# A change to a kernel

A Trainium2 kernel in Tile. Each change is traced through the code before it is run; then its result is given, and at the end why.

## The inputs

From the reference program:

~~~python
D_MODEL = 1024
BATCH = 1
SEQ = 2048
DEPTH = 1
CHUNK = 64
N_LEFT_CHUNKS = 8
A_HEADS = 8
A_HEAD_DIM = 64
A_WIDTH = A_HEADS * A_HEAD_DIM
REL_CLIP = 128
R_HEADS = 8
R_KEY_DIM = 64
R_VAL_DIM = 128
R_QK_WIDTH = R_HEADS * R_KEY_DIM
R_V_WIDTH = R_HEADS * R_VAL_DIM
ROPE_BASE = 10000.0
NORM_EPS = 1e-6
GN_EPS = 1e-5
NEG_INF = -1e30
IN_SPLITS = (A_WIDTH, A_WIDTH, A_WIDTH, A_WIDTH, R_QK_WIDTH, R_QK_WIDTH, R_V_WIDTH, R_V_WIDTH, D_MODEL, D_MODEL)
IN_WIDTH = 4 * A_WIDTH + 2 * R_QK_WIDTH + 2 * R_V_WIDTH + 2 * D_MODEL
kernel_name = "hybrid_chunk_attn_retention_gated"
_drawn_inputs = setup_inputs
def setup_inputs(seed: int = 0) -> dict:
    key = jax.random.key(seed)
    ks = jax.random.split(key, 10)
    x = jax.random.normal(ks[0], (BATCH, SEQ, D_MODEL), jnp.float32)
    norm_gain = 1.0 + 0.01 * jax.random.normal(ks[1], (DEPTH, D_MODEL), jnp.float32)
    w_in = jax.random.normal(ks[2], (DEPTH, D_MODEL, IN_WIDTH), jnp.float32) * D_MODEL ** -0.5
    rel_bias = 0.5 * jax.random.normal(ks[3], (DEPTH, A_HEADS, 2 * REL_CLIP + 1), jnp.float32)
    gn_gain = 1.0 + 0.01 * jax.random.normal(ks[4], (DEPTH, R_V_WIDTH), jnp.float32)
    w_out_attn = jax.random.normal(ks[5], (DEPTH, A_WIDTH, D_MODEL), jnp.float32) * A_WIDTH ** -0.5
    w_out_ret = jax.random.normal(ks[6], (DEPTH, R_V_WIDTH, D_MODEL), jnp.float32) * R_V_WIDTH ** -0.5
    w_out = jax.random.normal(ks[7], (DEPTH, D_MODEL, D_MODEL), jnp.float32) * D_MODEL ** -0.5
    final_gain = 1.0 + 0.01 * jax.random.normal(ks[8], (D_MODEL,), jnp.float32)
    return {"x": x, "norm_gain": norm_gain, "w_in": w_in, "rel_bias": rel_bias,
            "gn_gain": gn_gain, "w_out_attn": w_out_attn, "w_out_ret": w_out_ret,
            "w_out": w_out, "final_gain": final_gain}
def setup_inputs(seed=0):
    import zlib
    import numpy as np
    out = dict(_drawn_inputs(seed))
    spreads = {}
    factors = {'norm_gain': 7.951, 'rel_bias': 5.108, 'gn_gain': 8.0, 'final_gain': 5.996}
    for name, (base, spread) in spreads.items():
        noise = np.random.default_rng([zlib.crc32(name.encode()), seed]).standard_normal(out[name].shape)
        drawn = base * np.exp(spread * noise) if base else spread * noise
        out[name] = __import__('jax').numpy.asarray(drawn.astype(out[name].dtype))
    for name, factor in factors.items():
        out[name] = (out[name] * factor).astype(out[name].dtype)
    return out
~~~

## The kernel

This version passes the check below. Parts that the changes do not touch are left out, as marked.

~~~python
from collections import deque
from contextlib import ExitStack
import numpy as np
import concourse.bass as bass
import concourse.tile as tile
from concourse import mybir
from concourse._compat import with_exitstack
from concourse.masks import make_identity
F32 = mybir.dt.float32
F32R = mybir.dt.float32r
BF16 = mybir.dt.bfloat16
I32 = mybir.dt.int32
AF = mybir.ActivationFunctionType
ALU = mybir.AluOpType
AX = mybir.AxisListType
PSUM = bass.MemoryType.PSUM
DRAM = bass.MemoryType.DRAM
P = 128
SEQ = 2048
DM = 1024
CHUNK = 64
HEADS = 8
HD = 64
DV = 128
B = 512
NB = SEQ // B
T = 256
WIN = 640
ROPE_BASE = 10000.0
NORM_EPS = 1e-6
GN_EPS = 1e-5
MASK = 1e30
RSQRT_MAGIC = 1597463007.0
C_QA, C_KA, C_VA, C_GA = 0, 512, 1024, 1536
C_QR, C_KR, C_VR, C_GR = 2048, 2560, 3072, 4096
C_MA, C_MR = 5120, 6144
AHEAD = 3
PARTS = 8
RAWS = 3
SUMS = 4
CS = 6
E_PROJ = 21
E_ATT = 14
E_RET = 19
E_MRG = 20
PR_BUFS = 4
ATT_FILLS = (1.0, 1.25)
RET_FILLS = (2.7, 3.3)
TR_LATER = 16
KR_LATER = 30
YR_FROM = 2
YR_EVERY = 2
ONE = 31
# ... lines 54 to 72 left out
):
    nc = tc.nc
    gammas = [1.0 - 2.0 ** (-5.0 - h) for h in range(HEADS)]
    const = ctx.enter_context(tc.tile_pool(name="const", bufs=1))
    res = ctx.enter_context(tc.tile_pool(name="res", bufs=1))
    wp = ctx.enter_context(tc.tile_pool(name="wp", bufs=1))
    small = ctx.enter_context(tc.tile_pool(name="small", bufs=4))
    ps_acc = ctx.enter_context(tc.tile_pool(name="ps_acc", bufs=4, space=PSUM))
    dram = ctx.enter_context(tc.tile_pool(name="dram", bufs=1, space=DRAM))
    phase = [None]
    epool, xpool = [None], [None]
    def r32(ap):
        return ap.bitcast(F32)
    def ACC(name):
        return ps_acc.tile([P, 512], F32, tag="acc", name=name)
    def C(name, dt=F32):
        return wp.tile([P, 512], dt, tag="c", bufs=CS, name=name)
    def E(name, dt=F32, shape=(P, 512)):
        return epool[0].tile(list(shape), dt, tag="e", name=name)
    def TR(name):
        return xpool[0].tile([P, 512], F32, tag="tr", name=name)
    def D(name, shape, dt=F32):
        return dram.tile(list(shape), dt, name=name)
    def open_phase(name, e_bufs, tr_bufs=0):
        st = ExitStack()
        phase[0] = st
        epool[0] = st.enter_context(tc.tile_pool(name=f"e_{name}", bufs=e_bufs, reuse_waits="tile"))
        if tr_bufs:
            xpool[0] = st.enter_context(
                tc.tile_pool(name=f"tr_{name}", bufs=tr_bufs, space=PSUM, reuse_waits="tile")
            )
        return st
    class Ordered:
        def __init__(self, engine):
            self.engine = engine
        def __getattr__(self, name):
            op = getattr(self.engine, name)
            def call(*a, **k):
                return tc.keep_in_program_order(op(*a, **k))
            return call
    pe, act, dve, pool = Ordered(nc.tensor), nc.scalar, nc.vector, nc.gpsimd
    dma = nc.sync.dma_start
    ident = const.tile([P, P], F32, name="ident")
    make_identity(nc, ident)
    ng = const.tile([P, 8], F32, name="ng")
    nc.scalar.dma_start(ng, norm_gain.rearrange("o (k p) -> p (o k)", p=P))
    gn = const.tile([P, HEADS], F32, name="gn")
    nc.scalar.dma_start(gn, gn_gain.rearrange("o (k p) -> p (o k)", p=P))
    kdec = const.tile([P, 4, 8], F32, name="kdec")
    nc.scalar.dma_start(kdec, kdecay.rearrange("p (a b) -> p a b", a=4))
    NOH = 2 * ONE + 1
    ohr = const.tile([P, NOH + 32], F32R, name="ohr")
    flip = const.tile([P, P], F32, name="flip")
    nc.scalar.dma_start(flip, onehot[:, NOH + 32:NOH + 32 + P])
    R = [
        [res.tile([P, 4, B], F32R, tag=f"r{m}{n}", name=f"r{m}{n}") for n in range(2)]
# ... lines 129 to 150 left out
    def rsqrt(v, y, tmp, hv):
# ... lines 152 to 161 left out
        for _ in range(3):
            dve.tensor_tensor(tmp, y, y, ALU.mult)
            dve.tensor_tensor(tmp, tmp, hv, ALU.mult)
            dve.scalar_tensor_tensor(y, tmp, 1.5, y, ALU.add, ALU.mult)
    def split(dst_h, dst_l, src, eng=None):
        act.copy(dst_h, src)
        (eng or dve).tensor_tensor(dst_l, src, r32(dst_h), ALU.subtract)
    PRODUCTS = [(0, "b11", "x"), (4, "t2", "y"), (5, "t3", "v"), (1, "b21", "x"),
                (3, "t1", "z"), (2, "t4", "w"), (6, "b22", "z")]
    def to_parts(m, k, t, eng=None):
        split(R[m][0][:, k, :], R[m][1][:, k, :], t, eng)
    steps = [0]
# ... lines 174 to 176 left out
    hooks = {}
    def later(n, fn):
        deferred.append((steps[0] + n, len(deferred), fn))
        deferred.sort(key=lambda e: e[0])
    class Chunk:
        def __init__(self, job, c):
            self.job, self.c = job, c
            self.raw, self.parts, self.b = None, {}, None
            self.ps, self.started, self.done = {}, set(), set()
        def load(self):
            self.raw = []
            for j in range(self.job.kh):
                raw = wp.tile([P, 4, T], F32, tag="raw", bufs=RAWS, name=f"raw_{self.job.name}_{self.c}_{j}")
                dma(raw, self.job.stream(self.c, j))
                self.raw.append(raw)
        def half(self, j, c):
            return self.raw[j][:, :, c * P:(c + 1) * P]
        def make(self, key, src, eng):
            name = f"{self.job.name}_{self.c}_{key}"
            ws = [wp.tile([P, 4, P], F32R, tag="p", bufs=PARTS, name=f"w{i}_{name}") for i in "hl"]
            split(ws[0], ws[1], src, eng)
            self.parts[key] = ws
        def matmuls(self, o, ws, rs, start, stop):
            for k in range(4):
                mm = lambda a, b, first, last: pe.matmul(
                    o, a[:, k, :], b[:, k, :], start=first, stop=last, skip_group_check=True
                )
                mm(ws[0], rs[0], start and k == 0, False)
                mm(ws[0], rs[1], False, False)
                mm(ws[1], rs[0], False, stop and k == 3)
                if k < 3:
                    yield
        def bank(self, name):
            if name not in self.ps:
                self.ps[name] = ACC(f"ps_{self.job.name}_{self.c}_{name}")
            return self.ps[name]
    class Strassen(Chunk):
        def prepare(self, n):
            key = PRODUCTS[n][1]
            if self.b is None and (key[0] == "t" or not self.job.front):
                self.b = {f"b{j + 1}{c + 1}": self.half(j, c) for j in range(2) for c in range(2)}
                for dst, one, two in (("t1", "b12", "b11"), ("t2", "b22", "t1"), ("t3", "b12", "b22"), ("t4", "b21", "t2")):
                    t = wp.tile([P, 4, P], F32, tag="t", bufs=SUMS, name=f"{dst}_{self.job.name}_{self.c}")
                    pool.tensor_tensor(t, self.b[one], self.b[two], ALU.subtract)
                    self.b[dst] = t
            src = self.b[key] if key[0] == "t" else self.half(int(key[1]) - 1, int(key[2]) - 1)
            self.make(n, src, pool if n in self.job.lo_pool else dve)
        def product(self, n):
            job = self.job
            m, _, bank = PRODUCTS[n]
            o = self.bank(bank)
            first = bank not in self.started
            self.started.add(bank)
            yield from self.matmuls(o, self.parts.pop(n), R[m], first, True)
            name = f"{job.name}_{self.c}"
            ps, done = self.ps, self.done
            done.add(n)
            if n == 0:
                self.u2 = C(f"u2_{name}")
                act.copy(self.u2, ps["x"])
            elif n == 1:
                dve.tensor_tensor(self.u2, ps["y"], self.u2, ALU.add)
            elif n == 2:
                self.u3 = C(f"u3_{name}")
                dve.tensor_tensor(self.u3, ps["v"], self.u2, ALU.add)
            elif n == 3:
                job.epilogue(self.c, 0, 0, ps["x"], True)
            elif n == 4:
                c22 = C(f"c22_{name}")
                dve.tensor_tensor(c22, ps["z"], self.u3, ALU.add)
                job.epilogue(self.c, 1, 1, c22, False)
            elif n == 6:
                dve.tensor_tensor(self.u2, ps["z"], self.u2, ALU.add)
                job.epilogue(self.c, 0, 1, self.u2, False)
            if n in (4, 5) and 4 in done and 5 in done:
                dve.tensor_tensor(self.u3, ps["w"], self.u3, ALU.add)
                job.epilogue(self.c, 1, 0, self.u3, False)
    class Plain(Chunk):
        def at(self, n):
            kh = self.job.kh
            return n // (2 * kh), n // kh % 2, n % kh
        def prepare(self, n):
            c, i, j = self.at(n)
            if i == 0:
                self.make((c, j), self.half(j, c), dve)
        def product(self, n):
            job = self.job
            c, i, j = self.at(n)
            ws = self.parts[c, j] if i == 0 else self.parts.pop((c, j))
            if j == 0:
                self.got = job.before(self.c, i, c) if job.before else None
            o = self.bank((c, i))
            yield from self.matmuls(o, ws, R[job.resident[i, j]], j == 0, j == job.kh - 1)
            if j == job.kh - 1:
                job.epilogue(self.c, i, c, o, self.got)
    class Job:
        def __init__(self, name, n, stream, epilogue, lo_pool=(), kh=2, resident=None, before=None, front=0):
            self.name, self.kh, self.stream, self.epilogue = name, kh, stream, epilogue
            self.resident, self.lo_pool, self.before, self.front = resident, lo_pool, before, front
            self.chunks = [(Plain if resident else Strassen)(self, c) for c in range(n)]
            per = 7 if not resident else 4 * kh
            seq = [(c, n) for c in range(n) for n in range(per)]
            if front:
                seq = [(c, n) for c in range(front) for n in (0, 3)]
                seq += [(c, n) for c in range(front) for n in (5, 1, 2, 4, 6)]
                seq += [(c, n) for c in range(front, n) for n in range(7)]
            self.seq = [(self.chunks[c], n) for c, n in seq]
            self.size = 4 * len(self.seq)
    def dense(jobs):
        seq = [(job, ch, n) for job in jobs for ch, n in job.seq]
        order = [ch for job in jobs for ch in job.chunks]
        following = dict(zip(order, order[1:]))
        order[0].load()
        ready = 0
        seen = set()
        for at, (job, ch, n) in enumerate(seq):
            if ch not in seen:
                seen.add(ch)
                if ch in following:
                    following[ch].load()
            while ready < len(seq) and ready <= at + AHEAD:
                seq[ready][1].prepare(seq[ready][2])
                ready += 1
            yield from ch.product(n)
            for fn in hooks.get((job.name, ch.c, n), ()):
                fn()
            yield
    def step():
        steps[0] += 1
        while deferred and deferred[0][0] <= steps[0]:
            deferred.pop(0)[2]()
        try:
            next(stream[0])
        except StopIteration:
            while deferred:
                deferred.pop(0)[2]()
            return False
        return True
    def fill(n):
        credit[0] += n
        while credit[0] >= 1.0 and steps[0] < limit[0] and step():
            credit[0] -= 1.0
        credit[0] = min(credit[0], 1.0)
    def run_to(n):
        while steps[0] < n and step():
            pass
    gain = []
    def normed(toks, name, dve_too=False):
        n = len(toks)
        ss = small.tile([P, n, 2], F32, tag="ss", bufs=2, name=f"ss_{name}")
        rs, tm, hv, sq = (
            small.tile([P, n], F32, tag=f"n{v}", bufs=2, name=f"n{v}_{name}") for v in range(4)
        )
        xs = []
        for t, tok in enumerate(toks):
            xs.append([E(f"x_{name}_{t}_{f}") for f in range(2)])
            for f in range(2):
                dma(xs[t][f], x[0, tok:tok + P, 512 * f:512 * f + 512])
        for t in range(n):
            for f in range(2):
                junk = E(f"junk_{name}_{t}_{f}", BF16)
                if dve_too and f:
                    dve.tensor_tensor_reduce(
                        junk, xs[t][f], xs[t][f], 1.0, 0.0, ALU.mult, ALU.add, ss[:, t, f:f + 1]
                    )
                else:
                    act.activation(junk, xs[t][f], AF.Square, accum_out=ss[:, t, f:f + 1])
        dve.tensor_reduce(sq, ss, AX.X, ALU.add)
        dve.tensor_scalar(sq, sq, 1.0 / DM, NORM_EPS, ALU.mult, ALU.add)
        rsqrt(sq, rs, tm, hv)
        for t in range(n):
            for f in range(2):
                dve.scalar_tensor_tensor(xs[t][f], xs[t][f], rs[:, t:t + 1], gain[f], ALU.mult, ALU.mult)
        return xs
    def turned(src, name):
        ps = TR(f"pst_{name}")
        for k in range(4):
            pe.transpose(ps[:, k * P:(k + 1) * P], src[:, k * P:(k + 1) * P], ident)
        return ps
    def combos(t, a11, a12, a21, a22, name):
        s1, s2, s4 = (E(f"s{n}_{name}") for n in (1, 2, 4))
        pool.tensor_tensor(s1, a21, a22, ALU.add)
        dve.tensor_tensor(a21, a21, a11, ALU.subtract)
        dve.tensor_tensor(s2, s1, a11, ALU.subtract)
        pool.tensor_tensor(s4, a12, s2, ALU.subtract)
        return s1, s2, a21, s4
    def start_up():
        def into(m, t, src, eng=None):
            h, l = (R[m][n][:, :, t * P:(t + 1) * P] for n in range(2))
            split(h, l, src.rearrange("p (k c) -> p k c", k=4), eng)
        kept = []
        for g in range(2):
            xs = normed([(2 * g + t) * P for t in range(2)], f"0_{g}", True)
            for t in range(2):
                a = []
                for j in range(2):
                    ps = turned(xs[t][j], f"0_{g}_{t}_{j}")
                    into(j, 2 * g + t, ps)
                    a.append(E(f"a1{j + 1}_0_{g}_{t}"))
                    act.copy(a[j], ps)
                kept.append(a)
        yield
        for g in range(2):
            xs = normed([B + (2 * g + t) * P for t in range(2)], f"1_{g}", True)
            for tt in range(2):
                t = 2 * g + tt
                a = []
                for j in range(2):
                    ps = turned(xs[tt][j], f"1_{t}_{j}")
                    a.append(E(f"a2{j + 1}_0_{t}"))
                    act.copy(a[j], ps)
                into(2, t, a[1])
                s = combos(t, *kept[t], *a, f"0_{t}")
                for m, src in zip((4, 5, 3, 6), (s[1], s[2], s[0], s[3])):
                    into(m, t, src)
        yield
    def second_half(t):
        a, xs = [], []
        def rows(i):
            xs.extend(normed([(2 + i) * B + t * P], f"s1_{i}_{t}")[0])
        def turn(i):
            for j in range(2):
                ps = turned(xs[2 * i + j], f"s1_{i}_{t}_{j}")
                a.append(E(f"a{i}{j}_s1_{t}"))
                act.copy(a[-1], ps)
        def finish():
            s1, s2, s3, s4 = combos(t, *a, f"s1_{t}")
            for m, src in ((0, a[0]), (1, a[1]), (2, a[3]), (3, s1), (4, s2), (5, s3), (6, s4)):
                dma(
                    cscr[m][:, :, t * P:(t + 1) * P].rearrange("k p c -> p k c"),
                    src.rearrange("p (k c) -> p k c", k=4),
                )
        def go():
            rows(0)
            later(14, lambda: turn(0))
            later(20, lambda: rows(1))
            later(34, lambda: turn(1))
            later(38, finish)
        return go
    def reload(m):
        for k in range(4):
            a = E(f"hl_{m}_{k}")
            dma(a, cscr[m][k])
            to_parts(m, k, a, pool if k == 3 else dve)
    def w_stream(w, cols, n=2):
        def stream(c, j):
            rows = w.shape[1] // n
            return w[0, rows * j:rows * j + rows, cols[c]:cols[c] + T].rearrange("(k p) f -> p k f", p=P)
        return stream
    def plain(src, ps, name):
        if not ps:
            return src
        t = E(name)
        act.copy(t, src)
        return t
    def transposes(src, name):
        tr = TR(name)
        for t in range(4):
            pe.transpose(tr[:, t * P:(t + 1) * P], src[:, t * P:(t + 1) * P], ident)
        return tr
    def halves(t):
        return r32(t).rearrange("p (u n) -> p u n", u=2)
    def ep_qa(cc, b, j, src, ps):
        p = 2 * cc + j
        qh = E(f"qah_{b}_{p}", F32R)
        ql = E(f"qal_{b}_{p}", F32R)
        act.mul(qh, src, -0.125)
        dve.scalar_tensor_tensor(ql, src, -0.125, r32(qh), ALU.mult, ALU.subtract)
        dma(r32(qascr[p][b][:, :, 0, :]), halves(qh))
        dma(r32(qascr[p][b][:, :, 1, :]), halves(ql))
    def ep_ka(cc, b, j, src, ps):
        p = 2 * cc + j
        kh = E(f"kah_{b}_{p}", F32R)
        kl = E(f"kal_{b}_{p}", F32R)
        split(kh, kl, src)
        for i in range(2):
            dma(r32(kascr[2 * p + i][b][0:64, :]), r32(kh[64 * i:64 * i + 64, :]))
            dma(r32(kascr[2 * p + i][b][64:128, :]), r32(kl[64 * i:64 * i + 64, :]))
    def ep_va(cc, b, j, src, ps):
        p = 2 * cc + j
        v = plain(src, ps, f"vat_{b}_{p}")
        def rest():
            tr = transposes(v, f"trva_{b}_{p}")
            pv = tr.rearrange("p (t i d) -> p i t d", t=4, i=2)
            for i in range(2):
                vt = E(f"vat_{b}_{p}_{i}", F32R, (P, 4, P))
                split(vt[:, :, 0:HD], vt[:, :, HD:P], pv[:, i])
                dma(r32(vascr[2 * p + i][b]), r32(vt).rearrange("p t c -> p (t c)"))
        later(TR_LATER, rest)
    def rotary(src, c, s, name):
        xs = E(f"xs_{name}")
        for i in range(4):
            act.copy(xs[32 * i:32 * i + 32], src[32 * (i ^ 1):32 * (i ^ 1) + 32])
        r = E(f"r_{name}")
        dve.tensor_tensor(r, src, c, ALU.mult)
        pool.tensor_tensor(xs, xs, s, ALU.mult)
        dve.tensor_tensor(r, r, xs, ALU.add)
        return r
    tables = {}
    def load_tables(kind, cc, s):
        for i, j in ((0, 0), (1, 1), (1, 0), (0, 1)):
            b, p = 2 * s + i, 2 * cc + j
            key, src = (("k", b), rot_k[:, :, b * B:(b + 1) * B]) if kind == "k" else (
                ("q", p, b), rot_q[:, p, :, b * B:(b + 1) * B])
            if kind == "k" and j != i:
                continue
            tables[key] = [E(f"cs_{kind}_{cc}_{b}_{p}_{n}") for n in range(2)]
            for n in range(2):
                dma(tables[key][n], src[n])
    def ep_kr(cc, b, j, src, ps):
        p = 2 * cc + j
        nm = f"k_{b}_{p}"
# ... lines 489 to 492 left out
        for i in range(2):
            for n, t in enumerate((kh, kl)):
# ... lines 495 to 497 left out
                )
        def rest():
            pk = transposes(r, f"trkr_{b}_{p}")
            kd = E(f"kd_{nm}", shape=(P, 8, HD))
# ... lines 502 to 514 left out
    def ep_qr(cc, b, j, src, ps):
        p = 2 * cc + j
        nm = f"q_{b}_{p}"
        r = rotary(src, *tables["q", p, b], nm)
        qh = E(f"qrh_{nm}", F32R)
        ql = E(f"qrl_{nm}", F32R)
        split(qh, ql, r)
        dma(r32(qrscr[p][b][:, :, 0, :]), halves(qh))
        dma(r32(qrscr[p][b][:, :, 1, :]), halves(ql))
    def ep_vr(cc, b, j, src, ps):
        h = 2 * cc + j
        nm = f"{b}_{h}"
        v = plain(src, ps, f"vrt_{nm}")
        def rest():
            tr = transposes(v, f"trvr_{nm}")
            pv = tr.rearrange("p (t d) -> p t d", t=4)
            sm = small.tile([P, 4], F32, tag="vsum", name=f"vsum_{nm}")
# ... lines 532 to 541 left out
        later(TR_LATER, rest)
    def ep_gate(dst, silu):
        def epilogue(cc, b, j, src, ps):
            nm = f"g_{steps[0]}_{b}_{cc}_{j}"
            g = C(nm) if ps or silu else src
            act.activation(g, src, AF.Tanh, scale=0.5)
            if silu:
                dve.scalar_tensor_tensor(g, g, 1.0, src, ALU.add, ALU.mult)
            dma(dst[2 * cc + j][b], g)
        return epilogue
    def projection(name, s, kinds, lo_pool=(), front=0):
        cols = [col + T * cc for col, _, cc in kinds]
        def epilogue(c, i, j, src, ps):
            kinds[c][1](kinds[c][2], 2 * s + i, j, src, ps)
        for c, (col, _, cc) in enumerate(kinds):
            if col in (C_KR, C_QR):
                hooks[name, c - 1, 4] = [lambda cc=cc, k="k" if col == C_KR else "q": load_tables(k, cc, s)]
        return Job(name, len(kinds), w_stream(w_in, cols), epilogue, lo_pool, front=front)
    QA, KA, VA, KR, QR, VR = (
# ... lines 561 to 564 left out
    QKV = [QA[0], KA[0], KR[0], VA[0], VR[0], QR[0], KA[1], VR[1], KR[1], QA[1], VR[2], QR[1], VA[1], VR[3]]
    GATES = [(C_GA, ep_gate(uascr, True), cc) for cc in range(2)]
# ... lines 567 to 569 left out
    def fill_ya(s, i, m):
        for k in range(4):
            b = 2 * s + i
            a, u = E(f"ya_{k}_{b}"), E(f"yu_{k}_{b}")
            dma(a, oascr[k][b])
            dma(u, uascr[k][b])
            (pool if k % 2 else dve).tensor_tensor(a, a, u, ALU.mult)
            to_parts(m, k, a)
    def finish_yr(h, b):
        a, u = E(f"yr_{h}_{b}"), E(f"yv_{h}_{b}")
        dma(a, orscr[h // 2][b][h % 2])
        dma(u, urscr[h][b])
        dve.scalar_tensor_tensor(a, a, gn[:, h:h + 1], u, ALU.mult, ALU.mult)
        rb = TR(f"rb_{h}_{b}")
        row = NOH + 8 * b + h
        def rest():
            pe.matmul(rb, ohr[:, row:row + 1].broadcast_to([P, P]), rrow, start=True, stop=True)
            dve.tensor_tensor(a, rb, a, ALU.mult)
            dma(yrscr[h][b], a)
        later(8, rest)
    def fill_yr(s, i, j, m):
        for k in range(4):
            h, b = 4 * j + k, 2 * s + i
            a = E(f"yq_{h}_{b}")
            dma(a, yrscr[h][b])
            to_parts(m, k, a)
    def before_ba(s):
        def load(c, i, j):
            d, b = 2 * c + j, 2 * s + i
            g = E(f"ga_{d}_{b}")
            dma(g, mascr[d][b])
            return g
        return load
    def ep_ba(s):
        def epilogue(c, i, j, ps, g):
            dve.scalar_tensor_tensor(g, g, 1.0, ps, ALU.add, ALU.mult)
            dma(tascr[2 * c + j][2 * s + i], g)
        return epilogue
    def before_br(s):
        def load(c, i, j):
            d, b = 2 * c + j, 2 * s + i
            g, ta = E(f"gr_{d}_{b}"), E(f"ta_{d}_{b}")
            dma(g, mrscr[d][b])
            dma(ta, tascr[d][b])
            return g, ta
        return load
    def ep_br(s):
        def epilogue(c, i, j, ps, got):
            g, ta = got
            dve.scalar_tensor_tensor(g, g, 1.0, ps, ALU.add, ALU.mult)
            pool.tensor_tensor(g, g, ta, ALU.add)
            dma(mxscr[2 * s + i][2 * c + j], g)
        return epilogue
    def fill_wo(i, j, m):
        for k in range(4):
            a = E(f"wo_{i}_{j}_{k}")
            row = (4 * j + k) * P
            dma(a, w_out[0, row:row + P, 512 * i:512 * i + 512])
            to_parts(m, k, a)
    def mx_stream(c, j):
        b, u = c // 2, c % 2
        return mxscr[b][4 * j:4 * j + 4, :, T * u:T * u + T].rearrange("k p t -> p k t")
    rows_out = {}
    def before_out(c, i, j):
        t = 2 * c + j
        xr, fg = E(f"xr_{t}_{i}"), E(f"fg_{t}_{i}")
        dma(xr, x[0, t * P:(t + 1) * P, 512 * i:512 * i + 512])
        dma(
            fg, final_gain[512 * i:512 * i + 512].rearrange("(o d) -> o d", o=1).broadcast_to([P, 512]),
        )
        return xr, fg
    def ep_out(c, i, j, src, got):
# ... lines 642 to 644 left out
        if t not in rows_out:
            rows_out[t] = ({}, small.tile([P, 2], F32, tag="fs", bufs=4, name=f"fs_{t}"))
        halves_, fs = rows_out[t]
        halves_[i] = xr, fg
        junk = E(f"jk_{t}_{i}", BF16)
        act.activation(junk, xr, AF.Square, accum_out=fs[:, i:i + 1])
        if len(halves_) < 2:
            return
        ft, fr, tm, hv = (small.tile([P, 1], F32, tag=f"f{n}", bufs=2, name=f"f{n}_{t}") for n in range(4))
# ... lines 654 to 660 left out
    def attention(s, sbp, ps_wide):
        ATT_FILL = ATT_FILLS[s]
        wide = ps_wide.tile([P, 1536], F32, tag="wide", name="wide")
        kts, vts, qts, bts, ptd, ppv, prs = {}, {}, {}, {}, {}, {}, {}
        units = [(h, b, un) for h in range(HEADS) for b in (2 * s, 2 * s + 1) for un in range(2)]
        def load_kv(h, b):
            kts[h, b] = E(f"ka_{h}_{b}", F32R)
            dma(r32(kts[h, b]), r32(kascr[h][b]))
            vts[h, b] = E(f"va_{h}_{b}", F32R, (P, 4, P))
            dma(r32(vts[h, b]).rearrange("p t c -> p (t c)"), r32(vascr[h][b]))
        def load_q(h, b, un):
            q = E(f"qa_{h}_{b}_{un}", F32R, (P, 2, T))
            rows = qascr[h // 2][b][64 * (h % 2):64 * (h % 2) + 64, un]
            for half in range(2):
                dma(r32(q[64 * half:64 * half + 64]), r32(rows))
            qts[h, b, un] = q
        def load_bias(h):
            row = escr[h]
            bt = sbp.tile([P, WIN], F32, tag="bt", bufs=2, name=f"bt_{h}")
            dma(bt, bass.AP(tensor=row.tensor, offset=row.offset, ap=[[1, P], [1, WIN]]))
            bts[h] = bt
        def turn_bias(h):
            bt = bts[h]
            ps = ACC(f"psb_{h}")[:, 0:256]
            pe.matmul(ps, flip, bt[:, 384:640], start=True, stop=True)
            act.copy(bt[:, 384:640], ps)
            pool.memset(bt[0:64, WIN - 64:WIN], MASK)
            pool.memset(bt[64:128, 0:64], MASK)
        def soft(h, b, un, a):
# ... lines 690 to 708 left out
            pr = sbp.tile([P, WIN], F32, tag="pr", bufs=PR_BUFS, name=f"pr_{nm}")
            mn = small.tile([P, 1], F32, tag="mn", name=f"mn_{nm}")
            rsum = small.tile([P, 1], F32, tag="rsum", name=f"rsum_{nm}")
# ... lines 712 to 748 left out
        def product(h, b, un):
            pts = ptd.pop((h, b, un))
            if un == 0:
                ppv[h, b] = ps_wide.tile([P, 512], F32, tag="po", name=f"po_{h}_{b}")
            po = ppv[h, b]
            o = po[:, un * 256:(un + 1) * 256]
            for n, (j, ph, pl) in enumerate(pts):
                k = 2 * un + j if b > 0 else j + 4
                v4 = vts[h, b - 1 + k // 4][:, k % 4, :]
                pe.matmul(o, v4, ph, start=(n == 0), stop=False)
                pe.matmul(o, v4, pl, start=False, stop=(n == len(pts) - 1))
            if un == 1:
                oa = E(f"oa_{h}_{b}")[0:64]
                act.copy(oa, po[64:128])
                dve.tensor_tensor(oa, po[0:64], oa, ALU.add)
                dma(oascr[h // 2][b][64 * (h % 2):64 * (h % 2) + 64], oa)
        load_bias(0)
        if s:
            load_kv(0, 1)
        load_kv(0, 2 * s)
        load_q(0, 2 * s, 0)
        fill(8)
        turn_bias(0)
        fill(4)
        for m in range(len(units) + 2):
            if m < len(units):
                h, b, un = units[m]
                if m + 1 < len(units):
                    h2, b2, un2 = units[m + 1]
                    load_q(h2, b2, un2)
                    if un2 == 0:
                        if s and b2 == 2:
                            load_kv(h2, 1)
                        load_kv(h2, b2)
# ... lines 783 to 797 left out
    def retention(s, ps_ret):
        RET_FILL = RET_FILLS[s]
        ssq = ps_ret.tile([32, 512], F32, tag="ssq", bufs=1, name="ssq")
        state = epool[0].tile([HD, 2, DV], F32, tag="state", bufs=1, name="state")
        sstks = {}
        todo = [(p, st) for p in range(4) for st in range(4 * s, 4 * s + 4)]
        tiles, dms = {}, {}
        begun = [False]
        def load(p, st):
            b, un = st // 2, st % 2
            nm = f"{p}_{st}"
            ks = E(f"kr_{nm}", F32R, (P, 2, T))
            dma(r32(ks), r32(krscr[p][b][un]))
            qs, vs = [], []
            for i in range(2):
                q = E(f"qr_{nm}_{i}", F32R, (P, 2, T))
                for half in range(2):
                    dma(
                        r32(q[64 * half:64 * half + 64]),
                        r32(qrscr[p][b][64 * i:64 * i + 64, un]),
                    )
                qs.append(q)
                v = E(f"vr_{nm}_{i}", F32R, (P, 2, 2 * DV))
                dma(
                    r32(v), r32(vrscr[2 * p + i][b][:, 2 * un:2 * un + 2]).rearrange("p t n d -> p t (n d)")
                )
                vs.append(v)
            kd = E(f"kd_{nm}", F32R, (P, 2, T))
            dma(r32(kd), r32(kdscr[p][b][:, un]))
            tiles[p, st] = ks, qs, vs, kd.rearrange("p i (t c) -> p i t c", t=2)
            if st == 4:
                sstk = epool[0].tile([P, 2, DV], F32R, tag="sstk", bufs=2, name=f"sstk_{p}_{st}")
                dma(r32(sstk).rearrange("p i c -> p (i c)"), r32(skscr[p]))
                sstks[p, 4] = sstk
        def load_masks(p):
            dms[p] = [E(f"dm_{p}_{i}") for i in range(2)]
            for i in range(2):
                dma(dms[p][i], dmask[2 * p + i])
        def scores(p, st, i):
            nm = f"{p}_{st}_{i}"
            ks, qs, _, _ = tiles[p, st]
            sp = ps_ret.tile([P, 512], F32, tag="sr", bufs=2, name=f"sr_{nm}")
            for kk in range(2):
                o = sp[:, kk * T:(kk + 1) * T]
                kcol = ks[:, i, kk * P:(kk + 1) * P]
                pe.matmul(o, kcol, qs[i][:, 0, :], start=True, stop=False)
                pe.matmul(o, kcol, qs[i][:, 1, :], start=False, stop=True)
            sd = E(f"sd_{nm}")
            dve.tensor_tensor(sd, sp, dms[p][i], ALU.mult)
            sh = E(f"sh_{nm}", F32R)
            sl = E(f"sl_{nm}", F32R)
            split(sh, sl, sd)
            return sh, sl
        def update(p, st):
            _, _, vs, kd = tiles[p, st]
            kv = ACC(f"kv_{p}_{st}")
            if st == 4:
                dma(state.rearrange("p i c -> p (i c)"), stscr[p])
            for i in range(2):
                for kk in range(2):
                    pe.matmul(
                        kv[:, i * 256:(i + 1) * 256], kd[:, i, kk, :], vs[i][:, kk, :],
                        start=(kk == 0), stop=(kk == 1),
                    )
            kvv = kv.rearrange("p (i c) -> p i c", i=2)
            for i in range(2):
                if st == 0:
                    act.copy(state[:, i, :], kvv[0:64, i, 0:DV])
                    continue
                dve.scalar_tensor_tensor(
                    state[:, i, :], state[:, i, :], float(gammas[2 * p + i] ** T), kvv[0:64, i, 0:DV],
                    ALU.mult, ALU.add,
                )
            dve.tensor_tensor(state, kvv[0:64, :, DV:2 * DV], state, ALU.add)
            dve.tensor_tensor(state, kvv[64:128, :, 0:DV], state, ALU.add)
            dve.tensor_tensor(state, kvv[64:128, :, DV:2 * DV], state, ALU.add)
            sstk = epool[0].tile([P, 2, DV], F32R, tag="sstk", bufs=2, name=f"sstk_{p}_{st}")
            sstks[p, st + 1] = sstk
            act.copy(sstk[0:64], state)
            dve.tensor_tensor(sstk[64:128], state, r32(sstk[0:64]), ALU.subtract)
            if st == 3:
                dma(stscr[p], state.rearrange("p i c -> p (i c)"))
                dma(r32(skscr[p]), r32(sstk).rearrange("p i c -> p (i c)"))
        def output(p, st, i, parts, ops):
            _, qs, vs, _ = tiles[p, st]
            o = ops[:, i * T:(i + 1) * T]
# ... lines 884 to 894 left out
        def evacuate(p, st, ops):
            b, un = st // 2, st % 2
            nm = f"{p}_{st}"
            oz = E(f"oz_{nm}")
            act.copy(oz, ops)
            dma(
                orscr[p][b][:, :, un * T:(un + 1) * T].rearrange("i p t -> p i t"),
                oz.rearrange("p (i t) -> p i t", i=2),
            )
            o2 = E(f"o2_{nm}")
            pool.tensor_tensor(o2, oz, oz, ALU.mult)
            oh2 = E(f"o2h_{nm}", F32R)
            ol2 = E(f"o2l_{nm}", F32R)
            split(oh2, ol2, o2)
            def sums():
                for i in range(2):
                    r = 8 * b + 2 * p + i
                    for n, t in enumerate((oh2, ol2)):
                        pe.matmul(
                            ssq[:, un * T:(un + 1) * T], ohr[:, ONE - r:ONE - r + 32],
                            t[:, i * T:(i + 1) * T],
                            start=not begun[0], stop=(p == 3 and st == 4 * s + 3 and i == 1 and n == 1),
                            skip_group_check=True,
                        )
                        begun[0] = True
            return sums
        load_masks(0)
        load(*todo[0])
        pend = None
        items = [(p, st, i) for p, st in todo for i in range(2)]
        fill(RET_FILL * 2)
        parts = {items[0]: scores(*items[0])}
        fill(RET_FILL * 2)
        for n, (p, st, i) in enumerate(items):
            if i == 0:
                if (p, st) != todo[-1]:
                    p2, st2 = todo[todo.index((p, st)) + 1]
                    if st2 == 4 * s:
                        load_masks(p2)
                    load(p2, st2)
                ops = ps_ret.tile([P, 512], F32, tag="o", bufs=1, name=f"o_{p}_{st}")
            if n + 1 < len(items):
                parts[items[n + 1]] = scores(*items[n + 1])
            if i == 0 and st < 7:
                update(p, st)
            fill(RET_FILL)
            output(p, st, i, parts.pop((p, st, i)), ops)
            if i == 0 and pend:
                pend()
                pend = None
            if i == 1:
                pend = evacuate(p, st, ops)
                tiles.pop((p, st))
            fill(RET_FILL)
        fill(RET_FILL * 2)
        pend()
        rstd, tmp, hvv, var = (E(f"rt{n}")[0:32] for n in range(4))
        dve.tensor_scalar(var, ssq, 1.0 / DV, GN_EPS, ALU.mult, ALU.add)
        rsqrt(var, rstd, tmp, hvv)
        dve.tensor_copy(rrow[0:32], rstd)
        dve.tensor_tensor(rrow[32:64], rstd, r32(rrow[0:32]), ALU.subtract)
    rrow = const.tile([P, B], F32R, name="rrow")
    st = open_phase("proj0", E_PROJ, 4)
    for f in range(2):
        gain.append(E(f"gain_{f}"))
        nc.scalar.dma_start(
            gain[f], norm_gain[:, 512 * f:512 * f + 512].broadcast_to([P, 512]),
        )
    jobs = [
        projection("p0", 0, QKV, front=2),
        projection("g0", 0, GATES, (2, 5)),
        projection("p1", 1, QKV),
        projection("g1", 1, GATES, (2, 5)),
    ]
    RYA = {(0, 0): 0, (1, 0): 4}
    RYR = {(0, 0): 5, (0, 1): 1, (1, 0): 3, (1, 1): 2}
    RWO = {(0, 0): 6, (0, 1): 0, (1, 0): 4, (1, 1): 5}
# ... lines 972 to 977 left out
    end, at = {}, 0
# ... lines 979 to 981 left out
    def hook(name, c, n, fn):
        hooks.setdefault((name, c, n), []).append(fn)
    def in_resident(n):
        return PRODUCTS[n][0]
    for n in range(7):
        hook("g0", 13, n, lambda n=n: reload(in_resident(n)))
    hook("g1", 13, 0, lambda: fill_ya(0, 0, 0))
    hook("g1", 13, 1, lambda: fill_ya(0, 1, 4))
    for n, (i, j) in enumerate(RYR):
        hook("ba0", n, 0, lambda i=i, j=j: fill_yr(0, i, j, RYR[i, j]))
        hook("ba1", n, 0, lambda i=i, j=j: fill_yr(1, i, j, RYR[i, j]))
    for i in range(2):
        hook("br0", 2 + i, 0, lambda i=i: fill_ya(1, i, RYA[i, 0]))
        hook("br1", 1 + i, 0, lambda i=i: fill_wo(i, 1 - i, RWO[i, 1 - i]))
    hook("br1", 0, 0, lambda: fill_wo(0, 0, 6))
    hook("br1", 3, 4, lambda: fill_wo(1, 1, 5))
    stream = [dense(jobs)]
    for part in start_up():
        if steps[0] == 0:
            run_to(16)
    oh = E("oh", shape=(P, NOH + 32))
    nc.scalar.dma_start(oh, onehot[:, 0:NOH + 32])
    dve.tensor_copy(ohr, oh)
    pool.memset(r32(rrow), 0.0)
    ext = E("ext", shape=(HEADS, 257))
    nc.scalar.dma_start(ext, rel_rev)
    extn = E("extn", shape=(HEADS, 257))
    dve.tensor_scalar(extn, ext, -1.0, None, ALU.mult)
    nc.scalar.dma_start(escr[:, 511:768], extn)
    held = E("held", shape=(HEADS, 511))
    dve.tensor_copy(held, extn[:, 0:1].broadcast_to([HEADS, 511]))
    nc.scalar.dma_start(escr[:, 0:511], held)
    for t in range(4):
        later(60 + 70 * t, second_half(t))
    def heads(s):
        st = open_phase(f"att{s}", E_ATT)
        with tc.tile_pool(name=f"sbp{s}", bufs=1, reuse_waits="tile") as sbp:
            with tc.tile_pool(name=f"ps_wide{s}", bufs=1, space=PSUM, reuse_waits="tile") as ps_wide:
                attention(s, sbp, ps_wide)
        st.close()
        st = open_phase(f"ret{s}", E_RET)
        with tc.tile_pool(name=f"ps_ret{s}", bufs=1, space=PSUM, reuse_waits="tile") as ps_ret:
            retention(s, ps_ret)
        return st
# ... lines 1026 to 1028 left out
    st = heads(0)
# ... lines 1030 to 1032 left out
    st = open_phase("proj1", E_PROJ, 4)
# ... lines 1034 to 1037 left out
    st = heads(1)
# ... lines 1039 to 1041 left out
    st = open_phase("mrg", E_MRG, 4)
# ... lines 1043 to 1047 left out
def _constants():
    half = HD // 2
# ... lines 1050 to 1052 left out
    c = np.tile(cos, (4, 1))
# ... lines 1054 to 1065 left out
    kd = np.tile(kd.transpose(3, 0, 2, 1), (1, 1, 2, 1)).reshape(P, 32)
# ... lines 1067 to 1080 left out
_INS = ["x", "norm_gain", "w_in", "rel_rev", "gn_gain", "w_out_attn", "w_out_ret", "w_out",
        "final_gain", "rot_k", "rot_q", "dmask", "kdecay", "onehot"]
def kernel(**inputs):
# ... lines 1084 to 1090 left out
    for name in _INS:
        a = np.ascontiguousarray(given[name])
        arrays[f"in_{name}_dram"] = a
        args.append(
            nc.dram_tensor(f"in_{name}_dram", a.shape, mybir.dt.from_np(a.dtype), kind="ExternalInput").ap()
        )
    args.append(nc.dram_tensor("out_0_dram", (1, SEQ, DM), F32, kind="ExternalOutput").ap())
# ... lines 1098 to 1102 left out
~~~

## The check

Each version is built for the chip and then run in the instruction-level simulator with its race detector on. The run must end, and the outputs must be finite and agree with the reference within bounds. A version can fail by a data race, a semaphore race, a deadlock, NaN or inf, wrong values, a read of memory that it has not written, or a refusal by the build. The simulator fills memory that was never written with NaN and refuses most reads of bytes that still belong to an earlier tile. Tile gives a tile its slot at its first write; tiles of one tag take their slots in the order in which the code first writes them, while other ready work may be reordered; a deadlock over slots is found when the kernel is built. The race detector takes semaphore waits and drains, with what follows from them, as order. Queue order serves between TensorE's matmuls and transposes, except in the row-tile case below; on another engine it does not order a compute instruction's write after an earlier compute instruction's read, whatever the distance. It also counts as data races, when nothing orders them, two engines on one PSUM bank and 32-partition quadrant, reads included; two matmuls from different row tiles of one tiling mode into one bank and quadrant; and two Pool instructions in which different Q7 cores both read or both write the same 16 partitions, the cores being counted from each operand's start partition. A wait on an engine's compute instruction covers its earlier compute instructions. Most reads of SBUF or PSUM bytes last written under another tensor's name are refused, padding included.

## Change 1, to the kernel above

~~~diff
--- before.py
+++ after.py
@@ -37,12 +37,12 @@
 AHEAD = 3
 PARTS = 8
 RAWS = 3
-SUMS = 4
+SUMS = 3
 CS = 6
-E_PROJ = 21
-E_ATT = 14
-E_RET = 19
-E_MRG = 20
+E_PROJ = 22
+E_ATT = 15
+E_RET = 20
+E_MRG = 22
 PR_BUFS = 4
 ATT_FILLS = (1.0, 1.25)
 RET_FILLS = (2.7, 3.3)
@@ -213,12 +213,17 @@
     class Strassen(Chunk):
         def prepare(self, n):
             key = PRODUCTS[n][1]
-            if self.b is None and (key[0] == "t" or not self.job.front):
-                self.b = {f"b{j + 1}{c + 1}": self.half(j, c) for j in range(2) for c in range(2)}
-                for dst, one, two in (("t1", "b12", "b11"), ("t2", "b22", "t1"), ("t3", "b12", "b22"), ("t4", "b21", "t2")):
-                    t = wp.tile([P, 4, P], F32, tag="t", bufs=SUMS, name=f"{dst}_{self.job.name}_{self.c}")
-                    pool.tensor_tensor(t, self.b[one], self.b[two], ALU.subtract)
-                    self.b[dst] = t
+            b = self.b
+            if b is None:
+                b = self.b = {f"b{j + 1}{c + 1}": self.half(j, c) for j in range(2) for c in range(2)}
+            want = []
+            if n == 3 and self.c < self.job.front or n == 0 and not self.c < self.job.front:
+                want = [("t1", "b12", "b11"), ("t2", "b22", "t1"), ("t3", "b12", "b22")]
+            if key in ("b21", "t4") and "t4" not in b:
+                want += [("t4", "b21", "t2")]
+            for dst, one, two in want:
+                b[dst] = wp.tile([P, 4, P], F32, tag="t", bufs=SUMS, name=f"{dst}_{self.job.name}_{self.c}")
+                pool.tensor_tensor(b[dst], b[one], b[two], ALU.subtract)
             src = self.b[key] if key[0] == "t" else self.half(int(key[1]) - 1, int(key[2]) - 1)
             self.make(n, src, pool if n in self.job.lo_pool else dve)
         def product(self, n):
@@ -286,13 +291,12 @@
         seq = [(job, ch, n) for job in jobs for ch, n in job.seq]
         order = [ch for job in jobs for ch in job.chunks]
         following = dict(zip(order, order[1:]))
-        order[0].load()
         ready = 0
         seen = set()
         for at, (job, ch, n) in enumerate(seq):
             if ch not in seen:
                 seen.add(ch)
-                if ch in following:
+                if ch in following and following[ch].raw is None:
                     following[ch].load()
             while ready < len(seq) and ready <= at + AHEAD:
                 seq[ready][1].prepare(seq[ready][2])
@@ -320,21 +324,23 @@
     def run_to(n):
         while steps[0] < n and step():
             pass
-    gain = []
-    def normed(toks, name, dve_too=False):
-        n = len(toks)
+    gain, junks = [], []
+    def fetched(toks, name, ring=None):
+        xs = []
+        for t, tok in enumerate(toks):
+            xs.append([(ring or E)(f"x_{name}_{t}_{f}") for f in range(2)])
+            for f in range(2):
+                dma(xs[t][f], x[0, tok:tok + P, 512 * f:512 * f + 512])
+        return xs
+    def scaled(xs, name, dve_too=False):
+        n = len(xs)
         ss = small.tile([P, n, 2], F32, tag="ss", bufs=2, name=f"ss_{name}")
         rs, tm, hv, sq = (
             small.tile([P, n], F32, tag=f"n{v}", bufs=2, name=f"n{v}_{name}") for v in range(4)
         )
-        xs = []
-        for t, tok in enumerate(toks):
-            xs.append([E(f"x_{name}_{t}_{f}") for f in range(2)])
-            for f in range(2):
-                dma(xs[t][f], x[0, tok:tok + P, 512 * f:512 * f + 512])
         for t in range(n):
             for f in range(2):
-                junk = E(f"junk_{name}_{t}_{f}", BF16)
+                junk = junks[0].bitcast(BF16)[:, 512 * (dve_too and f):512 * (dve_too and f) + 512]
                 if dve_too and f:
                     dve.tensor_tensor_reduce(
                         junk, xs[t][f], xs[t][f], 1.0, 0.0, ALU.mult, ALU.add, ss[:, t, f:f + 1]
@@ -364,9 +370,18 @@
         def into(m, t, src, eng=None):
             h, l = (R[m][n][:, :, t * P:(t + 1) * P] for n in range(2))
             split(h, l, src.rearrange("p (k c) -> p k c", k=4), eng)
-        kept = []
+        kept, xx = [], []
+        junks.append(E("junk"))
         for g in range(2):
-            xs = normed([(2 * g + t) * P for t in range(2)], f"0_{g}", True)
+            xx.append(fetched([(2 * g + t) * P for t in range(2)], f"0_{g}"))
+        for f in range(2):
+            gain.append(E(f"gain_{f}"))
+            dma(gain[f], norm_gain[:, 512 * f:512 * f + 512].broadcast_to([P, 512]))
+        yield
+        xx.append(fetched([B + t * P for t in range(2)], "1_0", C))
+        yield
+        for g in range(2):
+            xs = scaled(xx[g], f"0_{g}", True)
             for t in range(2):
                 a = []
                 for j in range(2):
@@ -375,9 +390,10 @@
                     a.append(E(f"a1{j + 1}_0_{g}_{t}"))
                     act.copy(a[j], ps)
                 kept.append(a)
+        xx.append(fetched([B + (2 + t) * P for t in range(2)], "1_1"))
         yield
         for g in range(2):
-            xs = normed([B + (2 * g + t) * P for t in range(2)], f"1_{g}", True)
+            xs = scaled(xx[2 + g], f"1_{g}", True)
             for tt in range(2):
                 t = 2 * g + tt
                 a = []
@@ -393,7 +409,7 @@
     def second_half(t):
         a, xs = [], []
         def rows(i):
-            xs.extend(normed([(2 + i) * B + t * P], f"s1_{i}_{t}")[0])
+            xs.extend(scaled(fetched([(2 + i) * B + t * P], f"s1_{i}_{t}"), f"s1_{i}_{t}")[0])
         def turn(i):
             for j in range(2):
                 ps = turned(xs[2 * i + j], f"s1_{i}_{t}_{j}")
@@ -408,10 +424,10 @@
                 )
         def go():
             rows(0)
-            later(14, lambda: turn(0))
-            later(20, lambda: rows(1))
-            later(34, lambda: turn(1))
-            later(38, finish)
+            later(28, lambda: turn(0))
+            later(30, lambda: rows(1))
+            later(58, lambda: turn(1))
+            later(60, finish)
         return go
     def reload(m):
         for k in range(4):
@@ -586,7 +602,7 @@
             pe.matmul(rb, ohr[:, row:row + 1].broadcast_to([P, P]), rrow, start=True, stop=True)
             dve.tensor_tensor(a, rb, a, ALU.mult)
             dma(yrscr[h][b], a)
-        later(8, rest)
+        later(10, rest)
     def fill_yr(s, i, j, m):
         for k in range(4):
             h, b = 4 * j + k, 2 * s + i
@@ -767,9 +783,9 @@
             load_kv(0, 1)
         load_kv(0, 2 * s)
         load_q(0, 2 * s, 0)
-        fill(8)
+        fill(12)
         turn_bias(0)
-        fill(4)
+        fill(6)
         for m in range(len(units) + 2):
             if m < len(units):
                 h, b, un = units[m]
@@ -842,11 +858,10 @@
                 kcol = ks[:, i, kk * P:(kk + 1) * P]
                 pe.matmul(o, kcol, qs[i][:, 0, :], start=True, stop=False)
                 pe.matmul(o, kcol, qs[i][:, 1, :], start=False, stop=True)
-            sd = E(f"sd_{nm}")
-            dve.tensor_tensor(sd, sp, dms[p][i], ALU.mult)
+            dve.tensor_tensor(sp, sp, dms[p][i], ALU.mult)
             sh = E(f"sh_{nm}", F32R)
             sl = E(f"sl_{nm}", F32R)
-            split(sh, sl, sd)
+            split(sh, sl, sp)
             return sh, sl
         def update(p, st):
             _, _, vs, kd = tiles[p, st]
@@ -920,21 +935,17 @@
             return sums
         load_masks(0)
         load(*todo[0])
+        load(*todo[1])
         pend = None
         items = [(p, st, i) for p, st in todo for i in range(2)]
-        fill(RET_FILL * 2)
+        fill(12)
         parts = {items[0]: scores(*items[0])}
+        fill(RET_FILL)
+        parts[items[1]] = scores(*items[1])
         fill(RET_FILL * 2)
         for n, (p, st, i) in enumerate(items):
             if i == 0:
-                if (p, st) != todo[-1]:
-                    p2, st2 = todo[todo.index((p, st)) + 1]
-                    if st2 == 4 * s:
-                        load_masks(p2)
-                    load(p2, st2)
                 ops = ps_ret.tile([P, 512], F32, tag="o", bufs=1, name=f"o_{p}_{st}")
-            if n + 1 < len(items):
-                parts[items[n + 1]] = scores(*items[n + 1])
             if i == 0 and st < 7:
                 update(p, st)
             fill(RET_FILL)
@@ -945,6 +956,13 @@
             if i == 1:
                 pend = evacuate(p, st, ops)
                 tiles.pop((p, st))
+            if n + 2 < len(items):
+                parts[items[n + 2]] = scores(*items[n + 2])
+            if i == 1 and n + 3 < len(items):
+                p2, st2, _ = items[n + 3]
+                if st2 == 4 * s:
+                    load_masks(p2)
+                load(p2, st2)
             fill(RET_FILL)
         fill(RET_FILL * 2)
         pend()
@@ -955,11 +973,6 @@
         dve.tensor_tensor(rrow[32:64], rstd, r32(rrow[0:32]), ALU.subtract)
     rrow = const.tile([P, B], F32R, name="rrow")
     st = open_phase("proj0", E_PROJ, 4)
-    for f in range(2):
-        gain.append(E(f"gain_{f}"))
-        nc.scalar.dma_start(
-            gain[f], norm_gain[:, 512 * f:512 * f + 512].broadcast_to([P, 512]),
-        )
     jobs = [
         projection("p0", 0, QKV, front=2),
         projection("g0", 0, GATES, (2, 5)),
@@ -996,9 +1009,14 @@
     hook("br1", 0, 0, lambda: fill_wo(0, 0, 6))
     hook("br1", 3, 4, lambda: fill_wo(1, 1, 5))
     stream = [dense(jobs)]
-    for part in start_up():
-        if steps[0] == 0:
-            run_to(16)
+    begin = start_up()
+    next(begin)
+    jobs[0].chunks[0].load()
+    next(begin)
+    jobs[0].chunks[1].load()
+    next(begin)
+    run_to(16)
+    next(begin)
     oh = E("oh", shape=(P, NOH + 32))
     nc.scalar.dma_start(oh, onehot[:, 0:NOH + 32])
     dve.tensor_copy(ohr, oh)
@@ -1012,7 +1030,7 @@
     dve.tensor_copy(held, extn[:, 0:1].broadcast_to([HEADS, 511]))
     nc.scalar.dma_start(escr[:, 0:511], held)
     for t in range(4):
-        later(60 + 70 * t, second_half(t))
+        later(40 + 80 * t, second_half(t))
     def heads(s):
         st = open_phase(f"att{s}", E_ATT)
         with tc.tile_pool(name=f"sbp{s}", bufs=1, reuse_waits="tile") as sbp:
~~~

### Trace

1. Hunks in the diff's order.
- Constants: `SUMS` 4 to 3 (tag "t"), `E_PROJ` 21 to 22, `E_ATT` 14 to 15, `E_RET` 19 to 20, `E_MRG` 20 to 22 (tag "e").
- `Strassen.prepare`: the block differences t1..t4 are made at other products.
- `dense`: the first load is removed; a chunk already loaded is skipped.
- `normed` becomes `fetched` plus `scaled`; one shared `junk` tile, viewed as BF16.
- `start_up`: loads come first, `gain` moves in, one group of x uses tag "c", and there are more yields.
- `second_half`, `finish_yr`, `fill` counts: later delays.
- `scores`: the mask product is written into PSUM tile `sp`; `sd` is gone.
- `retention`: scores two items ahead, loads moved.
- Tail: `gain` loads removed, the generator is driven by hand, and the `later` times change.

2. Space. A "t" tile is 4·128·4 = 2048 B, and an "e" slot is 512·4 = 2048 B. Per partition, "t" gives back 2048 B.
- proj0: 21·2048 = 43008 becomes 45056.
- ret: 19·2048 + 1024 (`state`) + 2·1024 (`sstk`) = 41984 becomes 44032.
- mrg: 40960 becomes 45056.
- att: 14·2048 plus `bt` 2·2560 and `pr` 4·2560 = 44032 becomes 46080, plus whatever `soft` hides, which is the same before and after.

The largest phase is at least att before and grows by 2048, which the "t" tag returns. mrg and proj0 stay below att. No new overflow.

3. `prepare` for an ordinary chunk, for example chunk 2 of p0, or any chunk of g0. Does `SUMS = 3` suffice for four sums? The keys by n are 0 b11, 1 t2, 2 t3, 3 b21, 4 t1, 5 t4, 6 b22. At n = 0, `not self.c < self.job.front` holds and t1, t2, t3 take three slots. At n = 1 the split reads t2; at n = 2 the split reads t3 for the last time. At n = 3 the key is "b21", so t4 = b21 − t2 is written. t1 is still needed at n = 4 and t2 is an operand, but t3 has had its last read, so its slot comes free from work earlier in the code. Slots come from a free pool, so t4 can take it. This path closes.

4. `prepare` for front chunks, job p0 with `front=2`. The sequence is `[(c, n) for c in range(front) for n in (0, 3)]`, then `(5, 1, 2, 4, 6)` per chunk: (0,0), (0,3), (1,0), (1,3), (0,5), (0,1), (0,2), (0,4), (0,6), (1,5), and so on. With `AHEAD = 3`, trip `at` = 0 prepares the first four.
- (0,0): the key is b11; n = 0 but c is below front, so `want` is empty.
- (0,3): `n == 3 and self.c < self.job.front` holds, so `want` is t1, t2, t3. The key is "b21" and "t4" is not in `b`, so t4 is added. Four tiles of tag "t" are first written in one call, with three slots.

Can the fourth get a slot? Slots 0, 1, 2 hold t1_0, t2_0, t3_0. Their remaining readers are:
- t1_0: the split in prepare (0,4).
- t2_0: the subtraction that writes t4_0 itself, and the split in prepare (0,1).
- t3_0: the split in prepare (0,2).

All those splits are later in the code.

5. Could a later split be moved ahead and free a slot? ACT and DVE are plain `nc.scalar` and `nc.vector`, so ready work may be reordered, and p0 has an empty `lo_pool`. The split of t3_0 writes its two parts, tag "p". Tiles of one tag are first written in code order. The "p" order is (0,0), (0,3), (1,0), (1,3), (0,5), (0,1), (0,2), (0,4). The parts of (0,5) are split from t4_0: `src = self.b[key]` with key "t4". So the parts of (0,2) cannot be first written until the parts of (0,5) are, and those need t4_0 written. t4_0 needs a slot, freed at the earliest by (0,2) through t3_0 or (0,4) through t1_0. That is a closed ring:

t4_0 slot ← t3_0 release ← split (0,2) ← "p" order ← split (0,5) ← t4_0.

The t1_0 route closes the same way through (0,4). t2_0 cannot help because t4_0's own write reads it.

6. Is there more pressure behind it? (1,3) also makes t1_1 to t4_1, before (0,5) is reached, so eight "t" tiles are asked for before the first split of any sum. Their place in the tag's order is behind t4_0. In the older code the guard `key[0] == "t" or not self.job.front` delayed the sums of chunk 0 to (0,5) and of chunk 1 to (1,5), with four slots; there the first chunk's sums were all split by (0,4), before (1,5). That arrangement held; the new one does not.

7. The start-up hunk: does anything stop the code from reaching (0,3)? `next(begin)` three times, `jobs[0].chunks[0].load()` and `chunks[1].load()`, then `run_to(16)`. RAWS is 3: chunk 0 takes two raws, and chunk 1 takes two more, the fourth waiting. b11 and b21 (columns 0:128 of raw j = 0 and 1) are used at (0,0) and (0,3), b12 and b22 by the sums, b22 again at (0,6). Both chunk-0 raws live until (0,6), because `half(1, 1)` is read there, while raw j = 0 needs only b11 and b12, last read by t3_0. So the fourth raw can follow t3_0's subtraction; it adds no ring of its own. `run_to(16)` calls `step`, which enters `dense` and runs the four prepares at once. The code therefore issues t4_0's write on every build.

8. The remaining hunks, briefly. The `junk` view is an E tile of 512 fp32, so 1024 BF16 columns; ACT and DVE write different halves, and the results are never read. `fetched(..., "1_0", C)` takes four of six "c" slots, leaving two for u2 of chunks 0 and 1. `gain` is loaded before the first `scaled`. In `scores`, `sp` is written by DVE as fp32, which PSUM allows, with one PSUM input and `dms` from SBUF; ACT then reads it after DVE under Tile's dependencies. In `retention`, `load(*todo[1])` precedes `scores(*items[2])`, and item n + 3 is loaded at i = 1 before its scores at the next trip; the masks are replaced after the last scores of the old p. No value fault shows there.

9. Forecast. The ring in step 5 rests on printed lines only and holds under any reordering that keeps each tag's first-write order. It is met while slots are given out at the build, so no simulated fault can come earlier; no build refusal for space or operands was found. The expected outcome is a deadlock over the slots of tag "t".

Verdict before the run: it deadlocks (chance of passing: 4 in 100).

### Result

The version deadlocked.

~~~text
DeadlockException: Deadlock detected!
Tile t4_p0_0_676 (needed by I-677, InstTensorTensor from kernel.py::226) is waiting for a slot of tag 't' of pool 'wp' (bufs=3); all of that tag's slots are held by t1_p0_0_670, t2_p0_0_672, t3_p0_0_674.
Tile raw_p0_2_0_735 (needed by I-736, InstDMACopy from kernel.py::190) is waiting for a slot of tag 'raw' of pool 'wp' (bufs=3); all of that tag's slots are held by raw_p0_0_1_518, raw_p0_1_0_528, raw_p0_1_1_530.
If the tiles on a line above must be live at the same time, raise bufs= for their tag or give some of them another tag.
  line 1116, in kernel: with tile.TileContext(nc) as tc:
~~~

## Trying a fix

Steps 4 and 5 found it: `t4_p0_0_676` waits while `t1_p0_0_670`, `t2_p0_0_672` and `t3_p0_0_674` hold all three slots. The raw line follows from it. A repair must split t3 before t4's write and delay chunk 1's sums past chunk 0's t4; `SUMS = 3` then stays.

~~~diff
--- before.py
+++ after.py
@@ -218,7 +218,7 @@
                 b = self.b = {f"b{j + 1}{c + 1}": self.half(j, c) for j in range(2) for c in range(2)}
             want = []
-            if n == 3 and self.c < self.job.front or n == 0 and not self.c < self.job.front:
+            if n == 1 and self.c < self.job.front or n == 0 and not self.c < self.job.front:
                 want = [("t1", "b12", "b11"), ("t2", "b22", "t1"), ("t3", "b12", "b22")]
-            if key in ("b21", "t4") and "t4" not in b:
+            if key in ("b21", "t4") and "t2" in b and "t4" not in b:
                 want += [("t4", "b21", "t2")]
             for dst, one, two in want:
@@ -284,5 +284,5 @@
             if front:
                 seq = [(c, n) for c in range(front) for n in (0, 3)]
-                seq += [(c, n) for c in range(front) for n in (5, 1, 2, 4, 6)]
+                seq += [(c, n) for c in range(front) for n in (1, 2, 5, 4, 6)]
                 seq += [(c, n) for c in range(front, n) for n in range(7)]
             self.seq = [(self.chunks[c], n) for c, n in seq]
~~~

Front sums begin at product 1, and t4 follows product 2's split, which frees t3's slot. Chunk 1's three sums find t1, t2 and t4 of chunk 0 already split. Writing t1 and t3 frees the first raw, so the fourth raw waits on no later part. Products 1, 2 and 4 keep their order for u2 and u3. The main risk is a hidden ring over "e". Chance of passing: 62 in 100.

The patched version passed the check.

The pass confirms that the slot ring is gone and that no second fault, such as the feared one over "e", follows it (the patched version was not run on a chip). The patch cures the fault for the check and keeps `SUMS = 3`. It gives up the front sums at product 3 and product 5's place ahead of 1 and 2. "A repair must split t3 before t4's write" is too strong: the message itself names more slots or another tag as ways out, of which one more slot would take back the space that `SUMS = 3` gives. Splitting t1 first is no such way in the printed code, since product 4 reads `self.u3`, which product 2 makes. No edit was tested alone.

## Why change 1 failed

The deciding rule is that tiles of one tag are first written in code order; it is Tile's, as the check states it, and it binds the parts of tag "p" as well as the sums of tag "t". The ring itself comes from the code. Before the change, the kernel made the same four sums at product 5 with `SUMS = 4`, so t4 had its own slot.

On a chip. The build stops while the instructions are being ordered, so no program exists and nothing reaches a chip.

The trace in hindsight. Steps 4 and 5 decided it and hold. Step 7 is false in "Both chunk-0 raws live until (0,6)". Only raw j = 1 does, through `half(1, 1)`; raw j = 0 ends with t3's subtraction, as the same step then implies, and the message does not list chunk 0's raw j = 0 among the holders. The recount of step 2 (44032 to 46080 for att) and the eight sums of step 6 stand. Step 8's hunks never ran in the failing version; the patched version carries them unchanged and passes.

To carry over. When a change lowers the slots of a tag or makes its tiles earlier, list each tile's last reader in code order, with the order that the readers' own output tag imposes. A tile may wait for a slot that later code frees, as the fourth raw does for t3's subtraction. It deadlocks when every reader that could free a slot itself waits, directly or through a tag's order, for that tile.
